# A change to a kernel

A Trainium2 kernel in Tile. Each change is traced through the code before it is run; then its result is given, and at the end why.

## The inputs

From the reference program:

~~~python
D_MODEL = 1024
BATCH = 1
SEQ = 2048
DEPTH = 1
DEC_BATCH = 8
DEC_SEQ = 8
PAST_LEN = 4096
PAGE_SIZE = 128
ATT_HEADS = 8
ATT_KV_HEADS = 2
ATT_GROUP = ATT_HEADS // ATT_KV_HEADS
ATT_HEAD_DIM = 64
ATT_WIDTH = ATT_HEADS * ATT_HEAD_DIM
KV_WIDTH = ATT_KV_HEADS * ATT_HEAD_DIM
WINDOW = 128
ATT_BLOCK = 128
ROPE_THETA = 10000.0
GLA_HEADS = 4
GLA_WIDTH = D_MODEL // 2
GLA_DV = GLA_WIDTH // GLA_HEADS
GLA_KEY_WIDTH = GLA_WIDTH // 2
GLA_DK = GLA_KEY_WIDTH // GLA_HEADS
GLA_GATE_RANK = 16
GLA_GATE_TAU = 16.0
GLA_CHUNK = 16
EPS = 1e-6
NEG = -1e30
IN_COLS = 2 * ATT_WIDTH + 2 * KV_WIDTH + 2 * GLA_KEY_WIDTH + 2 * GLA_WIDTH + GLA_GATE_RANK + 2 * D_MODEL
kernel_name = "hybrid_swa_sink_gla_parallel_adaln_step"
_drawn_inputs = setup_inputs
def setup_inputs(seed: int = 0) -> dict:
    key = jax.random.key(seed)
    ks = jax.random.split(key, 24)
    f32 = jnp.float32
    win = min(WINDOW, PAST_LEN)
    def nrm(k, shape, s=1.0):
        return jax.random.normal(k, shape, f32) * s
    return {
        'x_prompt': nrm(ks[0], (BATCH, SEQ, D_MODEL)),
        'x_sample': nrm(ks[1], (DEC_BATCH, DEC_SEQ, D_MODEL)),
        'cache_win_k': nrm(ks[2], (DEPTH, DEC_BATCH, win, ATT_KV_HEADS, ATT_HEAD_DIM)),
        'cache_win_v': nrm(ks[3], (DEPTH, DEC_BATCH, win, ATT_KV_HEADS, ATT_HEAD_DIM)),
        'state_gla': nrm(ks[4], (DEPTH, DEC_BATCH, GLA_HEADS, GLA_DK, GLA_DV)),
        'c_prompt': nrm(ks[5], (BATCH, D_MODEL)),
        'c_sample': nrm(ks[6], (DEC_BATCH, D_MODEL)),
        'norm_g': 1.0 + nrm(ks[7], (DEPTH, D_MODEL), 0.02),
        'w_ada': nrm(ks[8], (DEPTH, D_MODEL, 3 * D_MODEL), D_MODEL ** -0.5),
        'b_ada': nrm(ks[9], (DEPTH, 3 * D_MODEL), 0.02),
        'w_in': nrm(ks[10], (DEPTH, D_MODEL, IN_COLS), D_MODEL ** -0.5),
        'q_norm_g': 1.0 + nrm(ks[11], (DEPTH, ATT_HEAD_DIM), 0.02),
        'k_norm_g': 1.0 + nrm(ks[12], (DEPTH, ATT_HEAD_DIM), 0.02),
        'attn_sinks': nrm(ks[13], (DEPTH, ATT_HEADS), 0.5),
        'w_gla_gate': nrm(ks[14], (DEPTH, GLA_GATE_RANK, GLA_KEY_WIDTH), GLA_GATE_RANK ** -0.5),
        'b_gla_gate': nrm(ks[15], (DEPTH, GLA_KEY_WIDTH), 0.02),
        'gla_norm_g': 1.0 + nrm(ks[16], (DEPTH, GLA_DV), 0.02),
        'w_branch_att': nrm(ks[17], (DEPTH, ATT_WIDTH, D_MODEL), ATT_WIDTH ** -0.5),
        'w_branch_gla': nrm(ks[18], (DEPTH, GLA_WIDTH, D_MODEL), GLA_WIDTH ** -0.5),
        'w_out': nrm(ks[19], (DEPTH, D_MODEL, D_MODEL), D_MODEL ** -0.5),
    }
def setup_inputs(seed=0):
    import zlib
    import numpy as np
    out = dict(_drawn_inputs(seed))
    spreads = {}
    factors = {'q_norm_g': 200.0,
     'k_norm_g': 26.575,
     'attn_sinks': 200.0,
     'b_gla_gate': 4.985,
     'gla_norm_g': 61.586}
    for name, (base, spread) in spreads.items():
        noise = np.random.default_rng([zlib.crc32(name.encode()), seed]).standard_normal(out[name].shape)
        drawn = base * np.exp(spread * noise) if base else spread * noise
        out[name] = __import__('jax').numpy.asarray(drawn.astype(out[name].dtype))
    for name, factor in factors.items():
        out[name] = (out[name] * factor).astype(out[name].dtype)
    return out
~~~

## The kernel

This version passes the check below. Parts that the changes do not touch are left out, as marked.

~~~python
from contextlib import ExitStack, nullcontext
import numpy as np
import concourse.bass as bass
import concourse.tile as tile
from concourse import mybir
F32 = mybir.dt.float32
F32R = mybir.dt.float32r
I32 = mybir.dt.int32
AF = mybir.ActivationFunctionType
ALU = mybir.AluOpType
AX = mybir.AxisListType
PSUM = bass.MemoryType.PSUM
DRAM = bass.MemoryType.DRAM
P = 128
D = 1024
NC = 8
NPT = 16
ST = 64
EPS = 1e-6
NEG = -1e30
NB = 576
NQK = 640
NA1 = 784
SEG = {m: n for n, m in enumerate((2, 4, 8, 16, 32, 64, 128))}
def f(ap):
    return ap.bitcast(F32)
# ... lines 27 to 32 left out
def sample_view(t):
    return t.rearrange("p a d t -> p (a d t)")[:, :2 * NC * ST].rearrange("p (d a t) -> p d (a t)", d=NC, a=2)
def sample_product(nc, out, x, w, rows, cs):
    for r in rows:
        for b in range(2):
            nc.tensor.matmul(out, x[:, r], w[b][:, r, cs], start=(r == rows[0] and b == 0),
                             stop=(r == rows[-1] and b == 1))
def sample_sum(nc, dst, ps):
    nc.scalar.copy(dst, ps[ST:2 * ST])
    nc.vector.tensor_tensor(dst, ps[:ST], dst, op=ALU.add)
# ... lines 43 to 54 left out
    nc.scalar.activation(e, c, AF.Exp, scale=-1.0)
# ... lines 56 to 66 left out
    ps = pp.tile([P, 512], F32, tag="pt", name=name)
# ... lines 68 to 92 left out
            ps = pp.tile([P, 2, 9], F32, tag="pt", name=f"modT{d}")
# ... lines 94 to 99 left out
def rstd_small(k, pool, ssq, T, n, name, tag, bufs=4):
# ... lines 101 to 106 left out
def phase_a1(k, cp, dp):
    tc, nc, I, O = k.tc, k.nc, k.i, k.o
    k.h_dram = {}
    k.oa_dram = {}
    with ExitStack() as es:
        wp = es.enter_context(tc.tile_pool(name="a1w", bufs=1))
        hp = es.enter_context(tc.tile_pool(name="a1h", bufs=2))
        xp = es.enter_context(tc.tile_pool(name="a1x", bufs=2))
        rp = es.enter_context(tc.tile_pool(name="a1r", bufs=2))
        ps_d = es.enter_context(tc.tile_pool(name="a1pd", bufs=2, space=PSUM))
        ps_s = es.enter_context(tc.tile_pool(name="a1ps", bufs=3, space=PSUM))
        ps_o = es.enter_context(tc.tile_pool(name="a1po", bufs=1, space=PSUM))
        ps_t = es.enter_context(tc.tile_pool(name="a1pt", bufs=2, space=PSUM))
        whi = wp.tile([P, NC, NA1], F32R, tag="whi", name="whi")
        wlo = wp.tile([P, NC, NA1], F32R, tag="wlo", name="wlo")
        cw = es.enter_context(tc.tile_pool(name="a1c", bufs=1))
        ctx = {}
        def load(i):
            T = P if i < NPT else ST
            c = ctx[i] = {"T": T}
            c["x"] = xp.tile([P, D], F32, tag="x", name=f"x{i}", bufs=2)
            c["h"] = xp.tile([P, NC, P], F32, tag="h", name=f"h{i}", bufs=4)
            nc.sync.dma_start(c["x"][:T], I["x_prompt"][i * P:(i + 1) * P, :] if i < NPT else I["x_sample"])
            if i not in early:
                nc.sync.dma_start(c["h"][:, :, :T], I["xT_prompt"][i] if i < NPT else I["xT_sample"])
            c["trig"] = rp.tile([P, 2, 64], F32, tag="trig", name=f"trig{i}", bufs=4)
            nc.sync.dma_start(c["trig"], I["trig"][:, i])
        early = k.order1[:3]
        with tc.tile_pool(name="a1m", bufs=1) as mp:
# ... lines 136 to 138 left out
        sp = es.enter_context(tc.tile_pool(name="a1s", bufs=2, reuse_waits="tile"))
# ... lines 140 to 161 left out
                    pt = ps_o.tile([P, 4, P], F32, tag="po", name=f"pt{i}_{g}")
# ... lines 163 to 171 left out
                pt = ps_t.tile([P, 1, 512], F32, tag="pt", name=f"pt{i}")
# ... lines 173 to 182 left out
            hs = hp.tile([P, 2, NC, P], F32R, tag="hs", name=f"hs{i}")
# ... lines 184 to 205 left out
            raw = rp.tile([P, NA1], F32, tag="raw", name=f"raw{i}")
# ... lines 207 to 222 left out
            raw = rp.tile([P, NA1], F32, tag="raw", name=f"raw{i}")
            for lo, hi in ((0, 512), (512, NA1)):
                pd = ps_d.tile([P, 512], F32, tag="pd", name=f"pd{i}_{lo}")[:, :hi - lo]
# ... lines 226 to 231 left out
            sq = rp.tile([P, NQK], F32, tag="sq", name=f"sq{i}", bufs=1)
            nc.scalar.activation(sq[:T], raw[:T, 0:NQK], AF.Square)
            ss = sp.tile([P, 10], F32, tag="ss", name=f"ss{i}")
# ... lines 235 to 269 left out
            nm = sp.tile([P, n], F32, tag="nm", name=f"nm{i}")
            es_ = sp.tile([P, n], F32, tag="es", name=f"es{i}")
# ... lines 272 to 330 left out
            po = ps_o.tile([P, 4, P], F32, tag="po", name=f"po{i}")
# ... lines 332 to 334 left out
                    pt = ps_t.tile([P, 4, P], F32, tag="pt", name=f"pp{i}_{n}_{g}")
# ... lines 336 to 343 left out
            oT = sp.tile([P, 4, P], F32, tag="oT", name=f"oT{i}")
# ... lines 345 to 348 left out
        def attn_sample():
            c = ctx[NPT]
            q, kk, v, T = c["q"], c["k"], c["v"], ST
# ... lines 352 to 356 left out
            pq = ps_t.tile([P, 4, P], F32, tag="pt", name="spq")
# ... lines 358 to 373 left out
            for g in range(2):
                pt = ps_t.tile([P, 4, P], F32, tag="pt", name=f"spk{g}")
# ... lines 376 to 378 left out
            pt = ps_t.tile([P, 4, P], F32, tag="pt", name="spkn")
# ... lines 380 to 399 left out
            pt = ps_t.tile([P, 4, P], F32, tag="pt", name="spp0")
# ... lines 401 to 403 left out
            pt = ps_t.tile([P, 4, P], F32, tag="pt", name="spp1")
# ... lines 405 to 407 left out
            po = ps_o.tile([P, 4, P], F32, tag="po", name="spo")
            for kv in range(2):
                rows = slice(kv * 64, kv * 64 + 64)
# ... lines 411 to 417 left out
            oT = sp.tile([P, 4, ST], F32, tag="oT", name="soT")
            nc.scalar.copy(oT, po[:, :, :ST])
            od = dp.tile([P, 4, ST], F32, tag="od_s", name="od_s")
# ... lines 421 to 433 left out
        for fn in (front, dense):
            for i in early:
                fn(i)
        pipeline(tc, k.order1, ((front, 1, 40), (gate, 5, 0), (load, 0, 0), (a, 5, 0), (dense, 2, 120), (b, 6, 0), (rope, 3, 0)), skip=(load, front, dense))
def pipeline(tc, items, stages, skip=()):
    for n in range(len(items) + max(lag for _, lag, _ in stages)):
        for fn, lag, later in stages:
            if (3 if fn in skip else 0) <= n - lag < len(items):
                with tc.high_priority(offset=-later) if later else nullcontext():
                    fn(items[n - lag])
class G:
    def __init__(self, key, T, m0, C):
# ... lines 446 to 519 stand in the diff
            nc.vector.scalar_tensor_tensor(la, pz, 0.0, az, op0=ALU.min, op1=ALU.subtract)
            c["la"] = la
        def sums(i):
            c = ctx[i]
            T, g, la = c["T"], c["g"], c["la"]
            R = sp.tile([P, g.L + 1, 2, T], F32, tag="R", name=f"R{i}")
            K = sp.tile([P, g.L, 2, T], F32, tag="X", name=f"X{i}")
            flat = lambda ap: ap.rearrange("p j t -> p (j t)")
            nc.gpsimd.memset(K[:, :, 1, T - 1:], 0.0)
            for l, m in enumerate(g.ms[:-1] + [g.C]):
                z = seg[:, SEG[m], :2 * T]
                nc.vector.tensor_tensor_scan(flat(R[:, l]), z, flat(la), 0.0, ALU.mult, ALU.add)
                nc.vector.tensor_tensor_scan(flat(K[:, l])[:, 0:2 * T - 1][:, ::-1], flat(la)[:, 1:][:, ::-1],
                                             z[:, 1:][:, ::-1], 0.0, ALU.add, ALU.mult)
            nc.scalar.activation(R[:, :g.L], R[:, :g.L], AF.Exp, scale=1 / 16)
# ... lines 535 to 609 stand in the diff
        def levels(i):
# ... lines 611 to 617 stand in the diff
                    for j in range(2):
                        nc.tensor.matmul(pl[:T, l - l0, 2 * j:2 * j + 2, :H],
                                         Kl[:, l, j, :] if l < L - 1 else c["kT"][:, j, :T], Q[:, j, l],
                                         start=True, stop=True)
                for l in range(l0, min(L, l0 + 2)):
                    m = g.ms[l]
                    n = H // m
                    nc.vector.copy_predicated(
                        AT[:T].rearrange("p h (n s m) -> p h n s m", s=2, m=m)[:, :, :, 1, :],
                        g.mask[:T, l, :].rearrange("p (n m) -> p n m", m=m).unsqueeze(1).to_broadcast((T, 4, n, m)),
# ... lines 628 to 648 stand in the diff
                    for j in range(2):
                        nc.vector.scalar_tensor_tensor(S[:, j], st["S"][:, j], dec[:, j, 0], pS[:, j],
                                                       op0=ALU.mult, op1=ALU.add)
                st["S"] = S
                if i == NPT - 1:
# ... lines 654 to 660 stand in the diff
                    qb = sp.tile([P, 2, 8, 72], F32, tag="K", name=f"sqb{j}")
                    nc.gpsimd.memset(qb, 0.0)
                    for hh in range(2):
                        r = slice(hh * 64, hh * 64 + 64)
                        nc.vector.tensor_copy(qb[r, hh, :, 0:8], c["qx"][r, j].rearrange("p (b t) -> p b t", b=8))
                    qb = qb.rearrange("p h b t -> p h (b t)")
                    for h in (2 * j, 2 * j + 1):
                        nc.tensor.matmul(po[:T, h, :], AT[:T, h, :], v[:T, h * P:(h + 1) * P], start=True, stop=False)
# ... lines 669 to 677 stand in the diff
                    nc.gpsimd.tensor_tensor(S0[:, j], S0[:, j], dec[:, j].to_broadcast((P, 8, P)), op=ALU.mult)
                for b in range(0, 8, 2):
                    pS = ps_l.tile([P, 2, 2, P], F32, tag="l", name=f"g_ss{b}")
                    for u in range(2):
                        for h in range(4):
                            j, r = h // 2, slice(h % 2 * 64, h % 2 * 64 + 64)
                            nc.tensor.matmul(pS[r, j, u, :], km[:, b + u, h * 64:h * 64 + 64], v[:T, h * P:(h + 1) * P],
                                             start=True, stop=True, skip_group_check=True)
                    nc.vector.tensor_tensor(S0[:, :, b:b + 2], S0[:, :, b:b + 2], pS, op=ALU.add)
# ... lines 687 to 694 stand in the diff
            for h in range(4):
                nc.vector.tensor_scalar(dv[:T, h], dv[:T, h], rs[:T, h:h + 1], 1.0, op0=ALU.mult, op1=ALU.mult)
        def store(i):
            c = ctx[i]
            T, dv = c["T"], c["dv"]
# ... lines 700 to 718 stand in the diff
            raw = rp.tile([P, NC, 256], F32, tag="raw", name="r" + name)
            nc.sync.dma_start(raw, src)
            wp = wps[k.units % 3]
            e = nc.vector if k.units < 2 else nc.gpsimd
            k.units += 1
            hi = wp.tile([P, NC, 256], F32R, tag="hi", name="h" + name)
            lo = wp.tile([P, NC, 256], F32R, tag="lo", name="l" + name)
# ... lines 726 to 801 stand in the diff
                gates = {}
                for key, r0, r1 in (("p", 0, P), ("s", P, 192)):
                    if key == "p" or NPT in tl:
                        gates[key] = sp.tile([r1 - r0, 256], F32, tag="gate" + key, name=f"gate{key}{bi}_{e}")
                        nc.sync.dma_start(gates[key], k.gates[r0:r1, cs])
                for t, o0, T in zip(tl, offs, sizes):
                    src = I["x_prompt"][t * P:(t + 1) * P, cs] if t < NPT else I["x_sample"][:, cs]
# ... lines 809 to 825 stand in the diff
                    nc.sync.dma_start(dst, y[:T])
def gate_rows(k, sp, pp, dp):
    nc, I = k.nc, k.i
    k.gates = dp.tile([192, D], F32, tag="gates", name="gates")
    sel = sp.tile([P, 192], F32, tag="sel", name="sel", bufs=1)
    nc.sync.dma_start(sel, I["sel"])
    for n in range(2):
        cs = slice(n * 512, n * 512 + 512)
# ... lines 834 to 840 left out
        for c0, c1 in ((0, P), (P, 192)):
            pg = pp.tile([P, 512], F32, tag="pt", name=f"gb{n}_{c0}")
            nc.tensor.matmul(pg[:c1 - c0], sel[:, c0:c1], m, start=True, stop=True)
            gt = sp.tile([P, 512], F32, tag="oT", name=f"gate{n}_{c0}")
            nc.scalar.copy(gt[:c1 - c0], pg[:c1 - c0])
            nc.sync.dma_start(k.gates[c0:c1, cs], gt[:c1 - c0])
def build(tc, ins, outs):
    k = K(tc, ins, outs)
    nc = tc.nc
    k.order1, k.order2 = list(range(NPT)), list(range(NPT))
    k.order1.insert(13, NPT)
    k.order2.insert(14, NPT)
    with ExitStack() as es:
        cp = es.enter_context(tc.tile_pool(name="cp", bufs=1))
        dp = es.enter_context(tc.tile_pool(name="dp", bufs=1, space=DRAM))
        k.lr = cp.tile([P, 17, 17], F32, tag="lr", name="lr")
# ... lines 857 to 865 stand in the diff
    0.04216964915394783, 0.03162277862429619, 0.0237137358635664, 0.017782794311642647, 0.01333521492779255,
    0.009999999776482582, 0.007498942315578461, 0.005623413249850273, 0.0042169648222625256, 0.003162277862429619,
    0.0023713738191872835, 0.0017782794311642647, 0.0013335214462131262, 0.0010000000474974513,
    0.0007498941849917173, 0.000562341301701963, 0.00042169648804701865, 0.0003162277862429619,
# ... lines 870 to 879 left out
def prepare(inp):
# ... lines 881 to 897 left out
    a["b_adaT"] = c(x["b_ada"][0][:2048].reshape(2, NC, P).transpose(2, 0, 1))
    a["b_gate"] = c(x["b_ada"][0][2048:].reshape(1, D))
    a["norm_gT"] = c(x["norm_g"][0].reshape(NC, P).T)
    w = x["w_in"][0]
# ... lines 902 to 913 stand in the diff
    a["w_b"] = c(units(np.concatenate([x["w_branch_att"][0][perm], x["w_branch_gla"][0]], 0)))
    a["w_o"] = c(units(x["w_out"][0]))
    part = np.arange(P) % 32
    a["sel9"] = (part[:, None] == np.arange(9)[None]).astype(np.float32)
    row = np.concatenate([np.zeros(P, int), 1 + np.arange(64) // 8])
    a["sel"] = (part[:, None] == row[None]).astype(np.float32)
# ... lines 920 to 925 stand in the diff
    pos = np.concatenate([np.arange(2048), 4096 + np.arange(64) % 8, np.zeros(64)]).astype(np.float32)
    ang = (pos[:, None] * inv[None, :]).astype(np.float32)
    co, si = np.cos(ang), np.sin(ang)
    tr = np.stack([np.concatenate([co, co], 1), np.concatenate([-si, si], 1)], 1)
# ... lines 930 to 942 left out
    bl, gg, tt = r // 32, (r // 8) % 4, r % 8
# ... lines 944 to 975 left out
~~~

## The check

Each version is built for the chip and then run in the instruction-level simulator with its race detector on. The run must end, and the outputs must be finite and agree with the reference within bounds. A version can fail by a data race, a semaphore race, a deadlock, NaN or inf, wrong values, a read of memory that it has not written, or a refusal by the build. The simulator fills memory that was never written with NaN and refuses most reads of bytes that still belong to an earlier tile. Tile gives a tile its slot at its first write; tiles of one tag take their slots in the order in which the code first writes them, while other ready work may be reordered; a deadlock over slots is found when the kernel is built. The race detector takes semaphore waits and drains, with what follows from them, as order. Queue order serves between TensorE's matmuls and transposes, except in the row-tile case below; on another engine it does not order a compute instruction's write after an earlier compute instruction's read, whatever the distance. It also counts as data races, when nothing orders them, two engines on one PSUM bank and 32-partition quadrant, reads included; two matmuls from different row tiles of one tiling mode into one bank and quadrant; and two Pool instructions in which different Q7 cores both read or both write the same 16 partitions, the cores being counted from each operand's start partition. A wait on an engine's compute instruction covers its earlier compute instructions. Most reads of SBUF or PSUM bytes last written under another tensor's name are refused, padding included.

## Change 1, to the kernel above

~~~diff
--- before.py
+++ after.py
@@ -446,74 +446,80 @@
         self.key, self.T, self.H, self.C = key, T, T // 2, C
         self.ms = [m0 >> n for n in range(m0.bit_length())]
         self.L = len(self.ms)
-def phase_a2(k, cp, dp):
+def block_of(k, bi):
+    tl = k.blocks[bi]
+    sizes = [P if t < NPT else ST for t in tl]
+    N = sum(sizes)
+    offs = [int(o) for o in np.cumsum([0] + sizes)]
+    ns = 1 if N <= 512 else 2
+    return tl, sizes, offs, N, [(u * N // ns, (u + 1) * N // ns) for u in range(ns)]
+def product(nc, ps, spl, w, cs, rows, x, xr):
+    for n0, r in enumerate(rows):
+        for n, (a, b) in enumerate(((0, 0), (0, 1), (1, 0))):
+            for u, (s0, s1) in enumerate(spl):
+                nc.tensor.matmul(ps[u][:, :s1 - s0], w[a][:, r, cs:cs + P], x[:, b, xr[n0], s0:s1],
+                                 start=(n0 == 0 and n == 0), stop=(n0 == len(rows) - 1 and n == 2))
+def phase_gla(k, dp):
     tc, nc, I, O = k.tc, k.nc, k.i, k.o
     k.og_dram = {}
+    k.zm_dram = {}
+    nb = len(k.blocks)
     with ExitStack() as es:
-        wp = es.enter_context(tc.tile_pool(name="a2w", bufs=1, reuse_waits="tile"))
-        ps = lambda name, bufs: es.enter_context(tc.tile_pool(name=name, bufs=bufs, space=PSUM, reuse_waits="tile"))
-        ps_d, ps_z, ps_e, ps_t, ps_o, ps_l = ps("a2pd", 2), ps("a2pz", 1), ps("a2pe", 1), ps("a2pt", 1), ps("a2po", 1), ps("a2pl", 2)
-        whi = wp.tile([P, NC, 1024], F32R, tag="whi", name="w2hi")
-        wlo = wp.tile([P, NC, 1024], F32R, tag="wlo", name="w2lo")
-        wg = wp.tile([17, 256], F32, tag="wg", name="wg")
+        tp = lambda name, bufs, **kw: es.enter_context(tc.tile_pool(name=name, bufs=bufs, reuse_waits="tile", **kw))
+        wp, rp, hp = tp("gdw", 3), tp("gdr", 1), tp("gdh", 1)
+        qp, vp, ep, gw = tp("gdq", 2), tp("gdv", 6), tp("gde", 3), tp("gdg", 1)
+        sp = tp("gds", 1)
+        ps_d, ps_z, ps_t, ps_o, ps_l = (tp("gp" + n, m, space=PSUM) for n, m in (("d", 3), ("z", 1), ("t", 1), ("o", 1), ("l", 2)))
+        split = {}
+        def unit(bi, key, src):
+            w = wp.tile([P, 2, NC, 256], F32R, tag="w", name=f"w{bi}_{key}")
+            if bi == 0:
+                raw = rp.tile([P, NC, 256], F32, tag="raw", name=f"r_{key}")
+                nc.sync.dma_start(raw, src)
+                nc.scalar.copy(w[:, 0], raw)
+                nc.vector.tensor_tensor(w[:, 1], raw, f(w[:, 0]), op=ALU.subtract)
+                split[key] = dp.tile([P, 2, NC, 256], F32R, tag="sw_" + key, name="sw_" + key)
+                nc.sync.dma_start(f(split[key]), f(w))
+            else:
+                nc.sync.dma_start(f(w), f(split[key]))
+            return w[:, 0], w[:, 1]
+        wg = gw.tile([17, 256], F32, tag="wg", name="wg")
         nc.sync.dma_start(wg, I["w_gate"])
+        gg = gw.tile([P, 1], F32, tag="gg", name="gg")
+        nc.sync.dma_start(gg, I["gla_gT"])
+        seg = gw.tile([P, 7, 2 * P], F32, tag="seg", name="seg")
+        nc.sync.dma_start(seg, I["seg"])
+        head2 = gw.tile([P, 2], F32, tag="head2", name="head2")
+        nc.sync.dma_start(head2, I["head2"])
         def buffers(g):
             T, key = g.T, g.key
             g.mask = gw.tile([P, g.L, g.H], I32, tag="mask" + key, name="mask" + key)
             nc.sync.dma_start(g.mask[:T], I["mask" + key])
-            g.nb = 2 if T == P else 1
-            g.AT, g.Q, g.QB = [], [], []
-            for u in range(g.nb):
-                at = cw.tile([P, 4, T], F32, tag=f"AT{key}{u}", name=f"AT{key}{u}")
-                nc.gpsimd.memset(at, 0.0)
-                q = cw.tile([P, 2, g.L, 2, g.H], F32, tag=f"Q{key}{u}", name=f"Q{key}{u}")
-                nc.gpsimd.memset(q, 0.0)
-                if T == P:
-                    qb = cw.tile([P, 2, 2, T], F32, tag=f"QB{u}", name=f"QB{u}")
-                    nc.gpsimd.memset(qb, 0.0)
-                    g.QB.append(qb)
-                g.AT.append(at)
-                g.Q.append(q)
-        qp = es.enter_context(tc.tile_pool(name="a2q", bufs=2, reuse_waits="tile"))
-        hp = es.enter_context(tc.tile_pool(name="a2h", bufs=3, reuse_waits="tile"))
-        ep = es.enter_context(tc.tile_pool(name="a2e", bufs=1, reuse_waits="tile"))
-        gw = es.enter_context(tc.tile_pool(name="a2g", bufs=1, reuse_waits="tile"))
-        vp = es.enter_context(tc.tile_pool(name="a2v", bufs=2, reuse_waits="tile"))
+            g.AT = gw.tile([P, 4, T], F32, tag="AT" + key, name="AT" + key)
+            nc.gpsimd.memset(g.AT, 0.0)
+            g.Q = gw.tile([P, 2, g.L, 2, g.H], F32, tag="Q" + key, name="Q" + key)
+            nc.gpsimd.memset(g.Q, 0.0)
+            if T == P:
+                g.QB = gw.tile([P, 2, 2, T], F32, tag="QB", name="QB")
+                nc.gpsimd.memset(g.QB, 0.0)
         gp, gs = G("p", P, 64, P), G("s", ST, 4, 8)
-        for d in range(0, NC, 2):
-            w = hp.tile([P, 2, 1024], F32, tag="hs", name=f"w2_{d}", bufs=3)
-            nc.sync.dma_start(w, I["w_a2"][:, d:d + 2, :])
-            for n in range(2):
-                nc.scalar.copy(whi[:, d + n, :], w[:, n])
-                nc.gpsimd.tensor_tensor(wlo[:, d + n, :], w[:, n], f(whi[:, d + n, :]), op=ALU.subtract)
-        cw = es.enter_context(tc.tile_pool(name="a2c", bufs=1, reuse_waits="tile"))
-        gg = gw.tile([P, 1], F32, tag="gg", name="gg")
-        nc.sync.dma_start(gg, I["gla_gT"])
-        seg = ep.tile([P, 7, 2 * P], F32, tag="seg", name="seg")
-        nc.sync.dma_start(seg, I["seg"])
         buffers(gp)
         buffers(gs)
-        sp = es.enter_context(tc.tile_pool(name="a2s", bufs=2, reuse_waits="tile"))
         st = {}
-        ctx = {}
-        def load(i):
-            T = P if i < NPT else ST
-            c = ctx[i] = {"T": T, "g": gp if i < NPT else gs}
-            c["hs"] = hp.tile([P, 2, NC, P], F32R, tag="hs", name=f"g_hs{i}", bufs=3)
-            nc.sync.dma_start(f(c["hs"] if i < NPT else sample_view(c["hs"])), f(k.h_dram[i]))
+        ctx = {i: {"T": P if i < NPT else ST, "g": gp if i < NPT else gs} for i in k.order2}
         def decay(i):
             c = ctx[i]
             T = c["T"]
             pz = ps_z.tile([P, 512], F32, tag="z", name=f"g_lr{i}")
             nc.tensor.transpose(pz[:17, :T], k.lr[:T, i, :], k.ident[:T, :T])
-            lrT = vp.tile([17, P], F32, tag="lrT", name=f"lrT{i}", bufs=1)
+            lrT = sp.tile([17, P], F32, tag="lrT", name=f"lrT{i}")
             nc.scalar.copy(lrT[:, :T], pz[:17, :T])
             pz = ps_z.tile([P, 2, P], F32, tag="z", name=f"g_z{i}")
             for j in range(2):
                 nc.tensor.matmul(pz[:, j, :T], wg[:, j * P:(j + 1) * P], lrT[:, :T], start=True, stop=True)
             pz = pz[:, :, :T]
-            az = qp.tile([P, 2, T], F32, tag="az", name=f"az{i}")
-            la = qp.tile([P, 2, T], F32, tag="la", name=f"la{i}")
+            az = sp.tile([P, 2, T], F32, tag="az", name=f"az{i}")
+            la = sp.tile([P, 2, T], F32, tag="la", name=f"la{i}", bufs=2)
             nc.scalar.activation(az, pz, AF.Abs)
             nc.scalar.activation(az, az, AF.Exp, scale=-1.0)
             nc.scalar.activation(az, az, AF.Ln, bias=1.0)
@@ -535,75 +541,43 @@
             nc.scalar.activation(R[:, g.L], la, AF.Exp, scale=1 / 16)
             nc.scalar.activation(K, K, AF.Exp, scale=1 / 16)
             c.update(R=R, K=K)
-        def project(i):
-            c = ctx[i]
-            T, hs = c["T"], c["hs"]
-            pd = [ps_d.tile([P, 512], F32, tag="pd", name=f"g_pd{i}_{u}") for u in range(2)]
-            q = qp.tile([P, 256], F32, tag="q", name=f"g_q{i}")
-            kk = qp.tile([P, 256], F32, tag="k", name=f"g_k{i}")
-            v = vp.tile([P, 512], F32, tag="v", name=f"g_v{i}", bufs=3)
-            if i == NPT:
-                for u in range(2):
-                    sample_product(nc, pd[u], sample_view(hs), (whi, wlo), range(NC), slice(u * 512, u * 512 + 512))
-                sample_sum(nc, q[:T], pd[0][:, 0:256])
-                nc.gpsimd.tensor_scalar(q[:T], q[:T], 0.125, 1.0, op0=ALU.mult, op1=ALU.mult)
-                sample_sum(nc, kk[:T], pd[0][:, 256:512])
-                sample_sum(nc, v[:T], pd[1])
-            else:
-                for u in range(2):
-                    for d in range(NC):
-                        for n, (a, b) in enumerate(((0, 0), (0, 1), (1, 0))):
-                            nc.tensor.matmul(pd[u], hs[:, a, d, :], (whi, wlo)[b][:, d, u * 512:u * 512 + 512],
-                                             start=(d == 0 and n == 0), stop=(d == NC - 1 and n == 2))
-                nc.scalar.activation(q, pd[0][:, 0:256], AF.Copy, scale=0.125)
-                nc.scalar.copy(kk, pd[0][:, 256:512])
-                nc.scalar.copy(v, pd[1])
-            c.update(q=q, k=kk, v=v)
         def operands(i):
             c = ctx[i]
-            T, g, q, kk, v, R, K = c["T"], c["g"], c["q"], c["k"], c["v"], c["R"], c["K"]
+            T, g, qkT, v, R, K = c["T"], c["g"], c["qkT"], c["v"], c["R"], c["K"]
             L = g.L
-            pt = ps_t.tile([P, 512], F32, tag="t", name=f"g_t{i}")
-            for n, s in enumerate((q, kk)):
-                for j in range(2):
-                    c0 = (n * 2 + j) * P
-                    nc.tensor.transpose(pt[:, c0:c0 + T], s[:T, j * P:(j + 1) * P], k.ident[:T, :T])
-            qkT = sp.tile([P, 2, 2, P], F32, tag="qkT", name=f"qkT{i}")
-            pt4 = pt.rearrange("p (a b c) -> p a b c", a=2, b=2)
-            nc.scalar.copy(qkT[:, 1, :, :T], pt4[:, 1, :, :T])
-            nc.scalar.copy(qkT[:, 0, :, :T], pt4[:, 0, :, :T])
             Kl = sp.tile([P, L - 1, 2, T], F32, tag="K", name=f"K{i}")
-            nc.gpsimd.tensor_tensor(Kl, qkT[:, 1:2, :, :T].to_broadcast((P, L - 1, 2, T)), K[:, :L - 1], op=ALU.mult)
-            Q = g.Q[i % g.nb]
+            nc.gpsimd.tensor_tensor(Kl, qkT[:, 1:2].to_broadcast((P, L - 1, 2, T)), K[:, :L - 1], op=ALU.mult)
+            Q = g.Q
             right = lambda ap, m: ap.rearrange("p g (n s m) -> p g n s m", s=2, m=m)[:, :, :, 1, :]
             for l, m in enumerate(g.ms):
                 for j in range(2):
                     r = slice(j * 64, j * 64 + 64)
                     nc.vector.tensor_tensor(
-                        Q[r, :, l, j, :].rearrange("p g (n m) -> p g n m", m=m), right(qkT[r, 0, :, :T], m),
+                        Q[r, :, l, j, :].rearrange("p g (n m) -> p g n m", m=m), right(qkT[r, 0], m),
                         right(R[r, l if m > 1 else L], m), op=ALU.mult)
             if i < NPT:
-                qb = g.QB[i % g.nb]
                 for j in range(2):
                     r = slice(j * 64, j * 64 + 64)
-                    nc.gpsimd.tensor_tensor(qb[r, :, j, :], qkT[r, 0], R[r, L - 1], op=ALU.mult)
+                    nc.gpsimd.tensor_tensor(g.QB[r, :, j, :], qkT[r, 0], R[r, L - 1], op=ALU.mult)
             else:
-                c["qx"] = sp.tile([P, 2, T], F32, tag="qx", name=f"qx{i}", bufs=1)
-                nc.vector.tensor_tensor(c["qx"], qkT[:, 0, :, :T], R[:, L - 1], op=ALU.mult)
+                c["qx"] = sp.tile([P, 2, T], F32, tag="qx", name=f"qx{i}")
+                nc.vector.tensor_tensor(c["qx"], qkT[:, 0], R[:, L - 1], op=ALU.mult)
             dec = sp.tile([P, 2, T // g.C, 1], F32, tag="dec", name=f"dec{i}", bufs=3)
             nc.scalar.copy(dec, R[:, L - 1].rearrange("p j (n m) -> p j n m", m=g.C)[:, :, :, g.C - 1:])
-            kdT = sp.tile([P, 2, T], F32, tag="kdT", name=f"kdT{i}", bufs=1)
-            nc.gpsimd.tensor_tensor(kdT, qkT[:, 1, :, :T], K[:, L - 1], op=ALU.mult)
-            pk = ps_e.tile([P, 2, P], F32, tag="e", name=f"g_kd{i}")
+            kdT = sp.tile([P, 2, T], F32, tag="kdT", name=f"kdT{i}")
+            nc.gpsimd.tensor_tensor(kdT, qkT[:, 1], K[:, L - 1], op=ALU.mult)
+            pr = sp.tile([P, 2, T], F32, tag="pr", name=f"pr{i}")
+            nc.gpsimd.tensor_tensor(pr, qkT[:, 0], qkT[:, 1], op=ALU.mult)
+            pk = ps_z.tile([P, 512], F32, tag="z", name=f"g_kd{i}")
             for j in range(2):
-                nc.tensor.transpose(pk[:T, j, :], kdT[:, j, :], k.ident)
-            kd = sp.tile([P, 256], F32, tag="kd", name=f"kd{i}")
-            nc.scalar.copy(kd[:T], pk[:T].rearrange("p a b -> p (a b)"))
+                nc.tensor.transpose(pk[:T, j * P:(j + 1) * P], kdT[:, j, :], k.ident)
+            for j in range(2):
+                nc.tensor.matmul(pk[:T, 256 + 2 * j:258 + 2 * j], pr[:, j, :], head2, start=True, stop=True)
+            kd = sp.tile([P, 256], F32, tag="kd", name=f"kd{i}", bufs=2)
             dg = sp.tile([P, 4], F32, tag="dg", name=f"dg{i}")
-            pr = sp.tile([P, 256], F32, tag="pr", name=f"pr{i}", bufs=1)
-            nc.gpsimd.tensor_tensor(pr[:T], q[:T], kk[:T], op=ALU.mult)
-            nc.vector.reduce_sum(dg[:T], pr[:T].rearrange("p (h d) -> p h d", h=4), axis=AX.X)
-            dv = sp.tile([P, 4, P], F32, tag="dv", name=f"dv{i}")
+            nc.scalar.copy(kd[:T], pk[:T, :256])
+            nc.scalar.copy(dg[:T], pk[:T, 256:260])
+            dv = sp.tile([P, 4, P], F32, tag="dv", name=f"dv{i}", bufs=2)
             nc.gpsimd.tensor_tensor(dv[:T], v[:T].rearrange("p (h d) -> p h d", h=4),
                                     dg[:T].unsqueeze(2).to_broadcast((T, 4, P)), op=ALU.mult)
             c.update(Kl=Kl, Q=Q, kT=qkT[:, 1], dv=dv, kd=kd, dec=dec)
@@ -611,7 +585,7 @@
             c = ctx[i]
             T, g, Kl, Q = c["T"], c["g"], c["Kl"], c["Q"]
             L, H = g.L, g.H
-            AT = c["AT"] = g.AT[i % g.nb]
+            AT = g.AT
             for l0 in range(0, L, 2):
                 pl = ps_l.tile([P, 2, 4, 64], F32, tag="l", name=f"g_l{i}_{l0}")
                 for l in range(l0, min(L, l0 + 2)):
@@ -628,21 +602,21 @@
                         pl[:T, l - l0, :, :H].rearrange("p h (n m) -> p h n m", m=m))
         def output(i):
             c = ctx[i]
-            T, g, dec, kd, v, AT, dv = c["T"], c["g"], c["dec"], c["kd"], c["v"], c["AT"], c["dv"]
+            T, g, dec, kd, v, dv = c["T"], c["g"], c["dec"], c["kd"], c["v"], c["dv"]
+            AT = g.AT
             po = ps_o.tile([P, 4, P], F32, tag="o", name=f"g_o{i}")
             if i < NPT:
                 first = "S" not in st
-                qb = g.QB[i % g.nb]
                 for h in range(4):
                     if not first:
-                        nc.tensor.matmul(po[:, h, :], qb[:, h // 2, h % 2, :], st["S"][:, h // 2, :], start=True, stop=False)
+                        nc.tensor.matmul(po[:, h, :], g.QB[:, h // 2, h % 2, :], st["S"][:, h // 2, :], start=True, stop=False)
                     nc.tensor.matmul(po[:, h, :], AT[:, h, :], v[:, h * P:(h + 1) * P], start=first, stop=True)
                 pS = ps_t.tile([P, 2, P], F32, tag="t", name=f"g_s{i}")
                 for h in range(4):
                     j, r = h // 2, slice(h % 2 * 64, h % 2 * 64 + 64)
                     nc.tensor.matmul(pS[r, j, :], kd[:, h * 64:h * 64 + 64], v[:, h * P:(h + 1) * P],
                                      start=True, stop=True, skip_group_check=True)
-                S = sp.tile([P, 2, P], F32, tag="S", name=f"S{i}")
+                S = sp.tile([P, 2, P], F32, tag="S", name=f"S{i}", bufs=2)
                 if first:
                     nc.vector.tensor_copy(S, pS)
                 else:
@@ -654,7 +628,9 @@
                     for j in range(2):
                         nc.sync.dma_start(O["pg"][2 * j:2 * j + 2].rearrange("h k v -> (h k) v"), S[:, j])
             else:
-                S0 = hp.tile([P, 2, 8, P], F32, tag="hs", name="S0", bufs=3)
+                both = wp.tile([P, 2, 8, 256], F32, tag="w", name="S0km")
+                S0 = both[:, 0].rearrange("p b (j v) -> p j b v", j=2)
+                km = both[:ST, 1]
                 for j in range(2):
                     nc.sync.dma_start(S0[:, j], I["s0"][:, 2 * j:2 * j + 2].rearrange("b h k v -> (h k) b v"))
                 for j in range(2):
@@ -669,9 +645,8 @@
                         for b in range(8):
                             nc.tensor.matmul(po[:T, h, :], qb[:, h % 2, b * 64:b * 64 + 64], S0[:, j, b, :],
                                              start=False, stop=(b == 7))
-                bm = sp.tile([ST, 8], F32, tag="bm", name="bm", bufs=1)
+                bm = sp.tile([ST, 8], F32, tag="bm", name="bm")
                 nc.sync.dma_start(bm, I["bmask"])
-                km = hp.tile([ST, 8, 256], F32, tag="hs", name="km", bufs=3)
                 nc.gpsimd.tensor_tensor(km, kd[:T].unsqueeze(1).to_broadcast((T, 8, 256)),
                                         bm.unsqueeze(2).to_broadcast((T, 8, 256)), op=ALU.mult)
                 for j in range(2):
@@ -687,8 +662,8 @@
                 for j in range(2):
                     nc.sync.dma_start(O["sg"][:, 2 * j:2 * j + 2].rearrange("b h k v -> (h k) b v"), S0[:, j])
             nc.vector.tensor_tensor(dv[:T], po[:T], dv[:T], op=ALU.add)
-            sq = sp.tile([P, P], F32, tag="sq", name=f"g_sq{i}", bufs=1)
-            ss = sp.tile([P, 4], F32, tag="ss", name=f"g_ssq{i}")
+            sq = sp.tile([P, P], F32, tag="sq", name=f"g_sq{i}")
+            ss = sp.tile([P, 4], F32, tag="ss", name=f"g_ssq{i}", bufs=2)
             for h in range(4):
                 nc.scalar.activation(sq[:T], dv[:T, h], AF.Square, accum_out=ss[:T, h:h + 1])
             rs = rstd_small(k, sp, ss, T, P, f"g_rs{i}", "rs")
@@ -700,19 +675,82 @@
             pt = ps_t.tile([P, 4, P], F32, tag="t", name=f"g_ot{i}")
             for h in range(4):
                 nc.tensor.transpose(pt[:, h, :T], dv[:T, h], k.ident[:T, :T])
-            oT = sp.tile([P, 4, P], F32, tag="oT", name=f"g_oT{i}", bufs=1)
+            oT = sp.tile([P, 4, P], F32, tag="oT", name=f"g_oT{i}")
             nc.scalar.activation(oT[:, :, :T], pt[:, :, :T], AF.Copy, scale=gg[:, 0:1])
             od = dp.tile([P, 4, T], F32, tag=f"og{i}", name=f"og{i}")
             nc.sync.dma_start(od, oT[:, :, :T])
             k.og_dram[i] = od
-        pipeline(tc, k.order2, ((store, 5, 0), (output, 4, 0), (levels, 3, 0), (load, 0, 0), (operands, 2, 0), (decay, 0, 0), (sums, 1, 0), (project, 1, 60)))
-def phase_de(k, blocks):
+        lags = ((store, 5), (output, 4), (levels, 3), (operands, 2), (decay, 0), (sums, 1))
+        steps = iter(range(len(k.order2) + 5))
+        def step():
+            n = next(steps, None)
+            for fn, lag in lags if n is not None else ():
+                if 0 <= n - lag < len(k.order2):
+                    fn(k.order2[n - lag])
+        R8 = list(range(NC))
+        def psum(name, spl):
+            return [ps_d.tile([P, 512], F32, tag="ps", name=f"{name}_{u}") for u in range(len(spl))]
+        for bi in range(nb):
+            tl, sizes, offs, N, spl = block_of(k, bi)
+            h = hp.tile([P, 2, NC, NB], F32R, tag="h", name=f"d_h{bi}")
+            for t, o0, T in zip(tl, offs, sizes):
+                for u in range(2):
+                    hd = k.h_dram[t][:, u] if t < NPT else k.h_dram[t][:, :, u * T:u * T + T]
+                    nc.sync.dma_start(f(h[:, u, :, o0:o0 + T]), f(hd))
+            if bi == 0:
+                step()
+                step()
+            qk = qp.tile([P, 2, 2, NB], F32, tag="qk", name=f"qk{bi}")
+            for n in range(2):
+                w = unit(bi, f"g{n}", I["w_g"][n])
+                for j in range(2):
+                    ps = psum(f"g{bi}_{n}{j}", spl)
+                    product(nc, ps, spl, w, j * P, R8, h, R8)
+                    for u, (s0, s1) in enumerate(spl):
+                        nc.scalar.activation(qk[:, n, j, s0:s1], ps[u][:, :s1 - s0], AF.Copy, scale=(0.125, 1.0)[n])
+            v = [vp.tile([P, 512], F32, tag="v", name=f"g_v{t}") for t in tl]
+            if NPT in tl:
+                hs = hp.tile([P, NC, 2 * ST], F32R, tag="hs", name="g_hs")
+                nc.sync.dma_start(f(hs), f(k.h_dram[NPT]))
+            for n in range(2):
+                w = unit(bi, f"g{2 + n}", I["w_g"][2 + n])
+                for t, o0, vt in zip(tl, offs, v):
+                    ps = ps_d.tile([P, 512], F32, tag="ps", name=f"v{t}_{n}")[:, :256]
+                    cs = slice(n * 256, n * 256 + 256)
+                    if t < NPT:
+                        for d in R8:
+                            for m, (a, b) in enumerate(((0, 0), (0, 1), (1, 0))):
+                                nc.tensor.matmul(ps, h[:, a, d, o0:o0 + P], w[b][:, d, :], start=(d == 0 and m == 0),
+                                                 stop=(d == NC - 1 and m == 2))
+                        nc.scalar.copy(vt[:, cs], ps)
+                    else:
+                        sample_product(nc, ps, hs, w, R8, slice(0, 256))
+                        sample_sum(nc, vt[:ST, cs], ps)
+            for t, o0, T, vt in zip(tl, offs, sizes, v):
+                ctx[t].update(qkT=qk[:, :, :, o0:o0 + T], v=vt)
+            at = (0, 6, 12, 18) if bi < nb - 1 else (0, 4, 8, 11, 14, 17, 20, 22)
+            zm = k.zm_dram[bi] = dp.tile([24, P, N], F32, tag=f"zm{bi}", name=f"zm{bi}")
+            for n in range(24):
+                if n in at:
+                    step()
+                if n % 2 == 0:
+                    key, src = (f"z{n // 2}", I["w_z"][n // 2]) if n < 8 else (f"m{n // 2 - 4}", I["w_m"][n // 2 - 4])
+                    w = unit(bi, key, src)
+                ps = psum(f"zm{bi}_{n}", spl)
+                product(nc, ps, spl, w, n % 2 * P, R8, h, R8)
+                ev = ep.tile([P, NB], F32, tag="ev", name=f"ev{bi}_{n}")
+                for u, (s0, s1) in enumerate(spl):
+                    nc.scalar.copy(ev[:, s0:s1], ps[u][:, :s1 - s0])
+                nc.sync.dma_start(zm[n], ev[:, :N])
+        for _ in range(6):
+            step()
+def phase_out(k):
     tc, nc, I, O = k.tc, k.nc, k.i, k.o
     with ExitStack() as es:
         tp = lambda name, bufs, **kw: es.enter_context(tc.tile_pool(name=name, bufs=bufs, reuse_waits="tile", **kw))
-        hp, rp, sp = tp("deh", 1), tp("der", 2), tp("des", 2)
+        rp, sp = tp("der", 2), tp("des", 2)
         wps = [tp(f"dew{n}", 1) for n in range(3)]
-        bp, s2 = tp("deb", 1), tp("det", 2)
+        op, mp_ = tp("deo", 1), tp("dem", 1)
         pse, psl = tp("depa", 3, space=PSUM), tp("depb", 5, space=PSUM)
         k.units = 0
         def unit(name, src):
@@ -726,76 +764,54 @@
             nc.scalar.copy(hi, raw)
             e.tensor_tensor(lo, raw, f(hi), op=ALU.subtract)
             return hi, lo
-        for bi, tl in enumerate(blocks):
-            sizes = [P if t < NPT else ST for t in tl]
-            N = sum(sizes)
-            offs = np.cumsum([0] + sizes)
-            ns = 1 if N <= 512 else 2
-            spl = [(u * N // ns, (u + 1) * N // ns) for u in range(ns)]
-            h = hp.tile([P, 2, NC, NB], F32R, tag="h", name=f"d_h{bi}")
-            o = bp.tile([P, 2, NC, NB], F32R, tag="o", name=f"d_o{bi}")
-            m = bp.tile([P, 2 * NC * NB], F32R, tag="m", name=f"d_m{bi}")
+        def split(hi, lo, src):
+            nc.scalar.copy(hi, src)
+            nc.vector.tensor_tensor(lo, src, f(hi), op=ALU.subtract)
+        for bi in range(len(k.blocks)):
+            tl, sizes, offs, N, spl = block_of(k, bi)
+            zm = k.zm_dram[bi]
+            o = op.tile([P, 2, NC, NB], F32R, tag="o", name=f"d_o{bi}")
+            m = mp_.tile([P, 2 * NC * NB], F32R, tag="m", name=f"d_m{bi}")
             np_ = N if NPT not in tl else N - ST
             mp = m[:, :2 * NC * np_].rearrange("p (a d t) -> p a d t", a=2, d=NC)
             ms = m[:, 2 * NC * np_:2 * NC * N].rearrange("p (d a t) -> p d a t", a=2, d=NC)
-            def product(name, pp, w, cs, rows, x, xr):
-                ps = [pp.tile([P, 512], F32, tag="ps", name=f"{name}_{u}") for u in range(ns)]
-                for n0, r in enumerate(rows):
-                    for n, (a, b) in enumerate(((0, 0), (0, 1), (1, 0))):
-                        for u, (s0, s1) in enumerate(spl):
-                            nc.tensor.matmul(ps[u][:, :s1 - s0], w[a][:, r, cs:cs + P], x[:, b, xr[n0], s0:s1],
-                                             start=(n0 == 0 and n == 0), stop=(n0 == len(rows) - 1 and n == 2))
-                return ps
-            def split(hi, lo, src):
-                nc.scalar.copy(hi, src)
-                nc.vector.tensor_tensor(lo, src, f(hi), op=ALU.subtract)
-            R8 = list(range(8))
-            for zu in range(4):
-                w = unit(f"z{bi}_{zu}", I["w_z"][zu])
-                if zu == 0:
-                    for t, o0, T in zip(tl, offs, sizes):
-                        for u in range(2):
-                            hd = k.h_dram[t][:, u] if t < NPT else k.h_dram[t][:, :, u * T:u * T + T]
-                            nc.sync.dma_start(f(h[:, u, :, o0:o0 + T]), f(hd))
-                for c in range(2):
-                    zc = zu * 2 + c
-                    od = k.oa_dram if zc < 4 else k.og_dram
-                    orw = sp.tile([P, NB + 32], F32, tag="orw", name=f"orw{bi}_{zc}", bufs=3)
-                    for t, o0, T in zip(tl, offs, sizes):
-                        nc.sync.dma_start(orw[:, o0:o0 + T], od[t][:, zc % 4])
-                    ps = product(f"z{bi}_{zc}", pse, w, c * P, R8, h, R8)
-                    for u, (s0, s1) in enumerate(spl):
-                        n = s1 - s0
-                        sg = sp.tile([P, 512], F32, tag="sg", name=f"sg{bi}_{zc}_{u}")
-                        nc.scalar.activation(sg[:, :n], ps[u][:, :n], AF.Sigmoid)
-                        nc.vector.tensor_tensor(sg[:, :n], ps[u][:, :n], sg[:, :n], op=ALU.mult)
-                        nc.vector.tensor_tensor(sg[:, :n], sg[:, :n], orw[:, s0:s1], op=ALU.mult)
-                        split(o[:, 0, zc, s0:s1], o[:, 1, zc, s0:s1], sg[:, :n])
-            for dj2 in range(4):
-                for c in range(2):
-                    dj = dj2 * 2 + c
-                    wm = unit(f"m{bi}_{dj}", I["w_m"][dj])
-                    pa = product(f"ma{bi}_{dj}", pse, wm, 0, R8, h, R8)
-                    pg = product(f"mg{bi}_{dj}", pse, wm, P, R8, h, R8)
-                    sa, sg = [], []
-                    for src, dst, nm in ((pa, sa, "sa"), (pg, sg, "sgg")):
-                        for u, (s0, s1) in enumerate(spl):
-                            t = s2.tile([P, 512], F32, tag=nm, name=f"{nm}{bi}_{dj}_{u}")
-                            nc.scalar.activation(t[:, :s1 - s0], src[u][:, :s1 - s0], AF.Sigmoid)
-                            dst.append(t)
-                    if c == 0:
-                        wb = unit(f"b{bi}_{dj2}", I["w_b"][dj2])
-                    qa = product(f"qa{bi}_{dj}", psl, wb, c * P, [0, 1, 2, 3], o, [0, 1, 2, 3])
-                    qg = product(f"qg{bi}_{dj}", psl, wb, c * P, [4, 5, 6, 7], o, [4, 5, 6, 7])
-                    for u, (s0, s1) in enumerate(spl):
-                        n = s1 - s0
-                        nc.vector.tensor_tensor(sa[u][:, :n], qa[u][:, :n], sa[u][:, :n], op=ALU.mult)
-                        nc.vector.tensor_tensor(sg[u][:, :n], qg[u][:, :n], sg[u][:, :n], op=ALU.mult)
-                        nc.vector.tensor_tensor(sa[u][:, :n], sa[u][:, :n], sg[u][:, :n], op=ALU.add)
-                        e = min(s1, np_)
-                        split(mp[:, 0, dj, s0:e], mp[:, 1, dj, s0:e], sa[u][:, :e - s0])
-                        if s1 > np_:
-                            split(ms[:, dj, 0], ms[:, dj, 1], sa[u][:, np_ - s0:n])
+            for zc in range(8):
+                od = k.oa_dram if zc < 4 else k.og_dram
+                z = sp.tile([P, NB], F32, tag="z", name=f"z{bi}_{zc}", bufs=3)
+                nc.sync.dma_start(z[:, :N], zm[zc])
+                orw = sp.tile([P, NB], F32, tag="orw", name=f"orw{bi}_{zc}", bufs=3)
+                for t, o0, T in zip(tl, offs, sizes):
+                    nc.sync.dma_start(orw[:, o0:o0 + T], od[t][:, zc % 4])
+                sg = sp.tile([P, NB], F32, tag="sg", name=f"sg{bi}_{zc}")
+                nc.scalar.activation(sg[:, :N], z[:, :N], AF.Sigmoid)
+                nc.vector.tensor_tensor(z[:, :N], z[:, :N], orw[:, :N], op=ALU.mult)
+                nc.vector.tensor_tensor(sg[:, :N], sg[:, :N], z[:, :N], op=ALU.mult)
+                split(o[:, 0, zc, :N], o[:, 1, zc, :N], sg[:, :N])
+            for dj in range(8):
+                gates = []
+                for s in range(2):
+                    t = sp.tile([P, NB], F32, tag=f"s{s}", name=f"s{s}_{bi}_{dj}")
+                    nc.sync.dma_start(t[:, :N], zm[8 + 2 * dj + s])
+                    nc.scalar.activation(t[:, :N], t[:, :N], AF.Sigmoid)
+                    gates.append(t)
+                if dj % 2 == 0:
+                    wb = unit(f"b{bi}_{dj // 2}", I["w_b"][dj // 2])
+                sums = []
+                for s in range(2):
+                    ps = [psl.tile([P, 512], F32, tag="ps", name=f"q{s}{bi}_{dj}_{u}") for u in range(len(spl))]
+                    rows = list(range(4 * s, 4 * s + 4))
+                    product(nc, ps, spl, wb, dj % 2 * P, rows, o, rows)
+                    sums.append(ps)
+                for u, (s0, s1) in enumerate(spl):
+                    n = s1 - s0
+                    sa, sg = gates[0][:, s0:s1], gates[1][:, s0:s1]
+                    nc.vector.tensor_tensor(sa, sums[0][u][:, :n], sa, op=ALU.mult)
+                    nc.vector.tensor_tensor(sg, sums[1][u][:, :n], sg, op=ALU.mult)
+                    nc.vector.tensor_tensor(sa, sa, sg, op=ALU.add)
+                    e = min(s1, np_)
+                    split(mp[:, 0, dj, s0:e], mp[:, 1, dj, s0:e], sa[:, :e - s0])
+                    if s1 > np_:
+                        split(ms[:, dj, 0], ms[:, dj, 1], sa[:, np_ - s0:n])
             for e in range(4):
                 w = unit(f"e{bi}_{e}", I["w_o"][e])
                 cs = slice(e * 256, e * 256 + 256)
@@ -809,17 +825,17 @@
                     dst = O["yp"][t * P:(t + 1) * P, cs] if t < NPT else O["ys"][:, cs]
                     x = sp.tile([P, 256], F32, tag="x", name=f"d_x{t}_{e}", bufs=3)
                     nc.sync.dma_start(x[:T], src)
-                    ps = (pse, psl)[t % 2].tile([P, 512], F32, tag="ps", name=f"e{t}_{e}")
+                    ps = pse.tile([P, 512], F32, tag="ps", name=f"e{t}_{e}")
                     gt = gates["p" if t < NPT else "s"]
                     y = sp.tile([P, 256], F32, tag="y", name=f"d_y{t}_{e}", bufs=3)
                     if t < NPT:
-                        for r in R8:
+                        for r in range(NC):
                             for n, (a, b) in enumerate(((0, 0), (0, 1), (1, 0))):
                                 nc.tensor.matmul(ps[:, :256], mp[:, a, r, o0:o0 + T], w[b][:, r, :],
                                                  start=(r == 0 and n == 0), stop=(r == 7 and n == 2))
                         nc.vector.tensor_tensor(y, ps[:, :256], gt, op=ALU.mult)
                     else:
-                        sample_product(nc, ps[:, :256], ms.rearrange("p d a t -> p d (a t)"), w, R8, slice(0, 256))
+                        sample_product(nc, ps[:, :256], ms.rearrange("p d a t -> p d (a t)"), w, list(range(NC)), slice(0, 256))
                         sample_sum(nc, y[:T], ps[:, :256])
                         nc.vector.tensor_tensor(y[:T], y[:T], gt[:T], op=ALU.mult)
                     nc.vector.tensor_tensor(y[:T], y[:T], x[:T], op=ALU.add)
@@ -857,9 +873,10 @@
         nc.gpsimd.memset(k.lr, 1.0)
         nc.scalar.preload_act_table_set("natural_log_exp_and_others")
         prologue(k, cp)
+        k.blocks = [[0, 1, 2, 3], [4, 5, 6, 7], [8, 9, 10, 11], [12, 13, 14, 15, NPT]]
         phase_a1(k, cp, dp)
-        phase_a2(k, cp, dp)
-        phase_de(k, [[0, 1, 2, 3], [4, 5, 6, 7], [8, 9, 10, 11], [12, 13, 14, 15, NPT]])
+        phase_gla(k, dp)
+        phase_out(k)
 INV_FREQ = [
     1.0, 0.7498942017555237, 0.5623413324356079, 0.4216965138912201, 0.3162277638912201, 0.23713736236095428,
     0.17782793939113617, 0.1333521455526352, 0.10000000149011612, 0.07498941570520401, 0.05623412877321243,
@@ -902,12 +919,12 @@
     o = np.cumsum([0, 512, 128, 128, 512, 256, 256, 512, 16, 512, 1024, 1024])
     s = {n: w[:, o[j]:o[j + 1]] for j, n in enumerate(["q", "k", "v", "za", "qg", "kg", "vg", "lr", "zg", "ma", "mg"])}
     rows = lambda m: m.reshape(-1, P, m.shape[1]).transpose(1, 0, 2)
+    units = lambda m: m.reshape(NC, P, -1, 256).transpose(2, 1, 0, 3)
     a["w_a1"] = c(rows(np.concatenate([s["q"], s["k"], s["v"], s["lr"]], 1)))
-    a["w_a2"] = c(rows(np.concatenate([s["qg"], s["kg"], s["vg"]], 1)))
+    a["w_g"] = c(units(np.concatenate([s["qg"], s["kg"], s["vg"]], 1)))
     a["w_gate"] = c(np.concatenate([x["w_gla_gate"][0], x["b_gla_gate"]], 0))
     a["gla_gT"] = c(x["gla_norm_g"][0].reshape(P, 1))
     perm = np.arange(512).reshape(2, 4, 64).transpose(1, 0, 2).reshape(512)
-    units = lambda m: m.reshape(NC, P, -1, 256).transpose(2, 1, 0, 3)
     a["w_z"] = c(units(np.concatenate([s["za"][:, perm], s["zg"]], 1)))
     mag = np.stack([s["ma"].reshape(D, 8, P), s["mg"].reshape(D, 8, P)], 2).reshape(D, 2048)
     a["w_m"] = c(units(mag))
@@ -920,6 +937,7 @@
     a["sel"][9] = 1
     a["maskp"], a["masks"] = _masks(P, 64), _masks(64, 4)
     a["seg"] = c(np.broadcast_to(np.stack([np.arange(2 * P) % m > 0 for m in SEG]), (P, 7, 2 * P)).astype(np.float32))
+    a["head2"] = (np.arange(P)[:, None] // 64 == np.arange(2)[None]).astype(np.float32)
     a["bmask"] = (np.arange(64)[:, None] // 8 == np.arange(8)[None]).astype(np.float32)
     a["ident"] = np.eye(P, dtype=np.float32)
     inv = np.array(INV_FREQ, np.float32)
~~~

### Trace

1. The diff, hunk by hunk.
 - `block_of` and `product`: moved to module level.
 - `phase_gla` header: pools `gdw` 3, `gdr` 1, `gdh` 1, `gdq` 2, `gdv` 6, `gde` 3, `gdg` 1 and `sp = tp("gds", 1)`. PSUM pools are d3, z1, t1, o1, l2. `unit` keeps split weights in DRAM.
 - `buffers`: one `g.AT`, one `g.Q` and one `g.QB`, where the prompt group had two of each.
 - `decay`: `lrT`, `az` and `la` move to `sp`, with `la` at bufs=2.
 - `project` is removed. `operands` takes `qkT` as a slice of the block's `qk`; `pr` and `head2` give `dg` by matmul in tag "z".
 - `levels` and `output`: single `AT` and `QB`. `S0` and `km` become halves of one "w" tile, `S0km`.
 - `store`: `oT` loses its explicit bufs.
 - Stepper: `lags` and `step()`, called between weight units; `zm` goes to DRAM.
 - `phase_out`: reads `zm`, `oa_dram` and `og_dram`; `w_g` and `head2` are added in `prepare`.

2. PSUM count: 3+1+1+1+2 = 8 tiles of one bank each, which is all eight banks and fits.
 SBUF per partition:
 - `gdw` 3×16 KiB = 48, `gdr` 8, `gdh` 36+4, `gdq` 2×9 = 18, `gdv` 12, `gde` 6.75.
 - `gdg` about 24, with seg 7 and Q 7.
 - `gds` about 38, with R 8, X 7 and K 6.
 The sum is about 195 KiB before the small `cp`, against the roughly 208 usable that the Trainium skill gives on its SBUF page. The margin is over 5 KiB as far as the printed tiles show.

3. `step()` order. At step n the calls are store(n-5), output(n-4), levels(n-3), operands(n-2), decay(n), sums(n-1), on positions of `order2`. Steps 0 and 1 run before block 0, then 4+4+4+8, making 22 = 17+5. The last step stands at n=22 of block 3, and the trailing six calls find the iterator empty. Operands of block 0 run at steps 2 to 5, after `ctx[t].update(qkT=..., v=...)`. Block 3 starts at step 14 with operands(12). The producers are in place.

4. `v` slots: bufs 6. After step 13, positions 10 and 11 are still unread by output, and block 3 adds five tiles, so seven are wanted. Does the fifth block? It waits for output(10), which needs earlier operands, AT, the state from output(9) and its PSUM tags, and nothing from the fifth tile. Other ready work may be reordered, so output(10) goes ahead and that wait is met.

5. `dv` has bufs=2, and store(i) at step i+5 comes after operands(i+2) at step i+4. The first write of dv(i+2) waits for store(i). store(i) needs `g_ot{i}` in tag "t", after `g_s{i}`, and nothing from dv(i+2). The wait resolves by reordering.

6. `g.Q` and `g.AT`: operands(n-3) writes Q at step n-1, and levels(n-3) reads it at step n before operands(n-2) rewrites it. AT is written by levels(n-4) at step n-1 and read by output(n-4) at step n before levels(n-3). Both hold with one copy.

7. `g.QB`: does the same hold? operands(i) writes it at step i+2 and operands(i+1) at step i+3. output(i) reads `g.QB[:, h // 2, h % 2, :]` at step i+4. For i=1: operands(1) at step 3, operands(2) at step 4, output(1) at step 5, so the read traced for tile 1 finds tile 2's queries. The removed `g.QB[i % g.nb]` alternated, and operands(i+2) at step i+4 came after output(i). Tile dependencies follow trace order, so the state term for every prompt tile after the first that has a next prompt operand in between uses the wrong queries. That is finite and wrong, if the kernel gets to run.

8. Tag "K" in `sp`, now one slot, holds `Kl` of `operands` and the two tiles `qb = sp.tile([P, 2, 8, 72], F32, tag="K", name=f"sqb{j}")` of the sample's output. `order2` has NPT at position 14, tile 14 at 15 and tile 15 at 16.
 - Step 17: levels(NPT), then operands(tile 14), which first writes K14.
 - Step 18: store(13), output(NPT), levels(tile 14), operands(tile 15).
 First-write order in the tag is K_NPT, K14, sqb0, sqb1, K15. K14 is freed only by its last reader, the matmuls in levels(14): `Kl[:, l, j, :] if l < L - 1`, L = 7.

9. Can levels(14) be reordered ahead of output(NPT)? Its PSUM tiles are `ps_l.tile(..., tag="l", name=f"g_l{i}_{l0}")`, with two slots. output(NPT), earlier in code, first writes four tiles of the same tag, `g_ss0`, `g_ss2`, `g_ss4` and `g_ss6`. Tiles of one tag are first written in code order, so `g_l14_0` comes after `g_ss6`.

10. What do the `g_ss` tiles need? `g_ss0` and `g_ss2` can take the two slots once `km` exists. Each is released by `nc.vector.tensor_tensor(S0[:, :, b:b + 2], S0[:, :, b:b + 2], pS, op=ALU.add)`. That add follows `nc.gpsimd.tensor_tensor(S0[:, j], S0[:, j], dec...)`, which overwrites what the `po` matmuls read as `S0[:, j, b, :]`. Those matmuls take `qb[:, h % 2, b * 64:b * 64 + 64]`, that is sqb0 and sqb1.

11. Closing the chain: sqb0's memset waits for K14's slot; K14 waits for levels(14); levels(14) waits for "l" slots after `g_ss6`; `g_ss4` and `g_ss6` wait for the adds of `g_ss0` and `g_ss2`; those wait for the S0 scaling, hence the `po` matmuls, hence sqb0. This is a cycle.
 With the former bufs=2, sqb0 took the slot K_NPT had left, and sqb1 could take sqb0's after heads 0 and 1, so K14 could stay live. One slot removes that way out.

12. `S0km` in "w": it is first written at n=14 of block 3, between the units of n=12 and n=14. The earlier units are consumed by products in code before it, so its wait for a slot resolves.

13. Other operands. `pr` and `kdT` are Pool on SBUF. The copies of `pk` are on ScalarE. `pk` holds 256+4 fp32, within one bank. `head2` is loaded before use, and `bm` too. In `phase_out`, `z` and the gates are read over `:N`, which `ev[:, :N]` wrote to `zm`. No fault shows here.

14. Weighing: the single "K" slot gives a cycle that no schedule can break under first-write order, found when the kernel is built. The stale `QB` would give wrong values, but only in a run. The forecast is that the build reports a slot deadlock around the sample's output.

Verdict before the run: it deadlocks (chance of passing: 3 in 100).

### Result

The version deadlocked.

~~~text
DeadlockException: Deadlock detected!
Tile sqb0_10699 (needed by I-10700, InstMemset from kernel.py::638) is waiting for a slot of tag 'K' of pool 'gds' (bufs=1); all of that tag's slots are held by K14_10467.
Tile g_ss4_10768 (needed by I-10769, InstMatmult from kernel.py::659) is waiting for a slot of tag 'l' of pool 'gpl' (bufs=2); all of that tag's slots are held by g_ss0_10748, g_ss2_10758.
Tile dv15_10862 (needed by I-10863, InstTensorTensor from kernel.py::581) is waiting for a slot of tag 'dv' of pool 'gds' (bufs=2); all of that tag's slots are held by dv14_10500, dv16_10215.
Tile g_o14_11039 (needed by I-11040, InstMatmult from kernel.py::612) is waiting for a slot of tag 'o' of pool 'gpo' (bufs=1); all of that tag's slots are held by g_o16_10695.
If the tiles on a line above must be live at the same time, raise bufs= for their tag or give some of them another tag.
  line 985, in kernel: with tile.TileContext(nc, schedule_with_timeline_sim=True) as tc:
~~~

## Trying a fix

Steps 8 to 11 found this cycle: `sqb0` waits for the only "K" slot, held by `K14`, and `g_ss4` waits for `g_ss0` and `g_ss2`. The `sqb` tiles need their own tag, cheaper than another "K" slot. Step 7's stale `g.QB` needs two alternating copies.

~~~diff
--- before.py
+++ after.py
@@ -501,6 +501,9 @@
             nc.gpsimd.memset(g.Q, 0.0)
             if T == P:
-                g.QB = gw.tile([P, 2, 2, T], F32, tag="QB", name="QB")
-                nc.gpsimd.memset(g.QB, 0.0)
+                g.QB = []
+                for u in range(2):
+                    qb = gw.tile([P, 2, 2, T], F32, tag=f"QB{u}", name=f"QB{u}")
+                    nc.gpsimd.memset(qb, 0.0)
+                    g.QB.append(qb)
         gp, gs = G("p", P, 64, P), G("s", ST, 4, 8)
         buffers(gp)
@@ -559,5 +562,5 @@
                 for j in range(2):
                     r = slice(j * 64, j * 64 + 64)
-                    nc.gpsimd.tensor_tensor(g.QB[r, :, j, :], qkT[r, 0], R[r, L - 1], op=ALU.mult)
+                    nc.gpsimd.tensor_tensor(g.QB[i % 2][r, :, j, :], qkT[r, 0], R[r, L - 1], op=ALU.mult)
             else:
                 c["qx"] = sp.tile([P, 2, T], F32, tag="qx", name=f"qx{i}")
@@ -610,5 +613,5 @@
                 for h in range(4):
                     if not first:
-                        nc.tensor.matmul(po[:, h, :], g.QB[:, h // 2, h % 2, :], st["S"][:, h // 2, :], start=True, stop=False)
+                        nc.tensor.matmul(po[:, h, :], g.QB[i % 2][:, h // 2, h % 2, :], st["S"][:, h // 2, :], start=True, stop=False)
                     nc.tensor.matmul(po[:, h, :], AT[:, h, :], v[:, h * P:(h + 1) * P], start=first, stop=True)
                 pS = ps_t.tile([P, 2, P], F32, tag="t", name=f"g_s{i}")
@@ -635,5 +638,5 @@
                     nc.sync.dma_start(S0[:, j], I["s0"][:, 2 * j:2 * j + 2].rearrange("b h k v -> (h k) b v"))
                 for j in range(2):
-                    qb = sp.tile([P, 2, 8, 72], F32, tag="K", name=f"sqb{j}")
+                    qb = sp.tile([P, 2, 8, 72], F32, tag="sqb", name=f"sqb{j}")
                     nc.gpsimd.memset(qb, 0.0)
                     for hh in range(2):
~~~

With its own slot `sqb0` waits for nothing behind it, and `sqb1` waits only for matmuls of heads 0 and 1, so the "l" slots drain. `output(i)` reads its `QB` copy before `operands(i+2)` rewrites it. The cost is 4.5 KiB plus 2 KiB per partition, on about 195 KiB, which should fit. What remains is a race hidden so far, such as between Pool reads of `qkT` by `pr` and `QB`. Chance of passing: 77 in 100.

The patched version passed the check.

The run confirms that the build finds no deadlock and that outputs agree with the reference; the patched version was not run on a chip. The tag "sqb" cures the cycle, and the second `QB` copy mends step 7's stale read, but no run tested either repair alone. The patch gives up 6.5 KiB per partition and the change's single `QB`; the rest of the change stays. The feared Pool race did not show.

## Why change 1 failed

The deciding rule, stated with the check, is that tiles of one tag are first written in code order. In the kernel before the change, bufs=2 for `sp` gave tag "K" a second slot, so `sqb0` could be written while `K14` was still live.

The second fault follows from trace order: a read takes the last write traced before it. With lags 2 and 4 for `operands` and `output`, one copy holds the next prompt tile's queries when `output` reads it for prompt tiles 1 to 12 and 14; before the change, `g.QB[i % g.nb]` alternated two.

On a chip. The build stops while the instructions are being ordered, so no program exists and nothing reaches a chip.

The trace in hindsight. The forecast before the change's run was right, and steps 8 to 11 decided it. Step 4's wait for a `v` slot resolves as it says: the patched version passes with six. Step 5's `dv` wait resolves too, with bufs=2 kept. Step 7's stale `g.QB` is a second fault read from the code; it was never run alone, and the patched version lacks it, with two tiles chosen by `i % 2`.

To carry over. When a pool's default bufs is cut, list every tile sharing each tag, rare branches such as the sample's included, in first-write order, and check that none of the holder's reads and writes itself waits, through another tag or any other dependency, for the waiting tile. When copies of a buffer are merged, check that each reader is traced before the next writer.
